# A change to a kernel

A Trainium2 kernel in raw Bass. Each change is traced through the code before it is run; then its result is given, and at the end why.

## The inputs

From the reference program:

~~~python
D_MODEL = 1024
BATCH = 1
SEQ = 512
DEPTH = 1
MIX_WIDTH = D_MODEL
POOL_WIDTH = D_MODEL // 4
POOL_WINDOWS = (2, 4, 8, 16)
POOL_GROUP = POOL_WIDTH // len(POOL_WINDOWS)
HEAD_DIM = 64
ATTN_WIDTH = MIX_WIDTH - POOL_WIDTH
N_HEADS = ATTN_WIDTH // HEAD_DIM
DILATED_CONFIGS = ((128, 1), (512, 4), (2048, 16))
BLOCK = 128
ROPE_THETA = 10000.0
IN_WIDTH = POOL_WIDTH + 3 * ATTN_WIDTH
_FF_RAW = -(-8 * D_MODEL // 3)
D_FF = ((_FF_RAW + 255) // 256) * 256
EPS = 1e-6
CHUNK = 64
Q_BLOCK = 128
H_DIFF = 4
H_FOX = 6
H_CHUNK = 6
N_PREV_CHUNKS = 8
REL_CLIP = 128
D_FF_2 = 2816
CONV_WIDTH = 3
PLE_DIM = 256
NEG_INF = -1e30
W_DIFF = H_DIFF * HEAD_DIM
W_FOX = H_FOX * HEAD_DIM
W_CHUNK = H_CHUNK * HEAD_DIM
MIX_WIDTH_2 = W_DIFF + W_FOX + W_CHUNK
IN_SIZES = (W_DIFF,) * 5 + (W_FOX,) * 3 + (H_FOX,) + (W_CHUNK,) * 3
IN_COLS = sum(IN_SIZES)
IN_SPLITS = tuple(int(c) for c in np.cumsum(IN_SIZES)[:-1])
_drawn_inputs = setup_inputs
def setup_inputs(seed=0):
    out = dict(first_inputs(seed))
    for name, value in second_inputs(seed + 1).items():
        if name != "x":
            out[name + "_2"] = value
    return out
def setup_inputs(seed=0):
    import zlib
    import numpy as np
    out = dict(_drawn_inputs(seed))
    spreads = {}
    factors = {'qk_gain_2': 3.888,
     'lam_params_2': 8.0,
     'subln_gain_2': 5.3,
     'rel_bias_2': 8.0,
     'conv_b_2': 6.306,
     'ln_ple_2': 38.568,
     'ln_ffn_2': 3.699}
    for name, (base, spread) in spreads.items():
        noise = np.random.default_rng([zlib.crc32(name.encode()), seed]).standard_normal(out[name].shape)
        drawn = base * np.exp(spread * noise) if base else spread * noise
        out[name] = __import__('jax').numpy.asarray(drawn.astype(out[name].dtype))
    for name, factor in factors.items():
        out[name] = (out[name] * factor).astype(out[name].dtype)
    return out
~~~

## The kernel

This version passes the check below. Parts that the changes do not touch are left out, as marked.

~~~python
from contextlib import ExitStack
import numpy as np
import concourse.bass as bass
from concourse import mybir
P = 128
S = 512
T = S // P
D = 1024
KB = D // P
FF = 2816
MT = FF // P
HD = 64
# ... lines 13 to 15 left out
RB = 2
CHUNK = KB * CW
QUARTER = CHUNK // 4
KIB = 1024
HALF = 256
# ... lines 21 to 46 left out
STRASSEN = 9
STEPS = 2 * STRASSEN
# ... lines 49 to 59 stand in the diff
    if i < STRASSEN:
        return ("P1", "P5", "P6", "P4")
    return ("P3", "P2", "P7") if i == STEPS - 1 else ("P2", "P3", "P7")
def steps_before(d, i):
    return 7 * STRASSEN * d + 4 * min(i, STRASSEN) + 3 * max(i - STRASSEN, 0)
def part_at(d, i, name):
    return steps_before(d, i) + order_of(d, i).index(name) + 1
def step_end(d, i):
# ... lines 68 to 75 stand in the diff
    shared = d and (i > 0 or k > 2)
    return 5 * STRASSEN * d + 3 * min(i, STRASSEN) + 2 * max(i - STRASSEN, 0) + k - shared
# ... lines 78 to 84 stand in the diff
    return SEVEN * p + (k + 4)
def gate_pieces_done(q, k):
# ... lines 87 to 92 left out
    first = [("post", 0), ("pre", 0), ("post", 1), ("pre", 1), ("hook", 0)]
# ... lines 94 to 113 left out
    return sum(w for _, w in columns(chunk))
# ... lines 115 to 143 left out
    elif kind in ("S", "exp", "N", "T", "E", "PV"):
        k = [i for i, c in enumerate(chunks) if c[0] in ATTENDED and s[1] in maps_of(c)][0]
    elif kind in ("N2", "mix", "T2"):
        k = [i for i, c in enumerate(chunks) if c == ("d", s[1])][0]
    elif kind in ("split", "split_lo", "split_rest"):
# ... lines 149 to 168 left out
        self.at, self.early = {}, early
# ... lines 170 to 180 left out
def mixer_plan(chunks, units, diff_maps, tables, outs, late):
    b = int(diff_maps > 0)
    slots, first = Slots({k for k, chunk in enumerate(chunks) if chunk[0] == "d"}), {}
# ... lines 184 to 190 left out
        first[k] = n
# ... lines 192 to 209 left out
    end = n
# ... lines 211 to 246 left out
    at = -1
    for n, (m, t) in enumerate(units):
        at = max(at + 1, ready[m // 2])
# ... lines 250 to 290 left out
def block1_plan():
# ... lines 292 to 294 left out
    late = [(("out", 0, 2), ("poolmix", 1)), (("out", 0, 3), None), (("out", 1, 2), None), (("out", 1, 3), None)]
    return chunks, units, mixer_plan(chunks, units, 0, {}, (0, 2, 4, 6), late)
def block2_plan():
# ... lines 298 to 305 left out
    late = [(("out", 0, 2), ("mixT", 1)), (("out", 1, 2), ("mixT", 1)), (("out", 0, 3), None), (("out", 1, 3), None)]
# ... lines 307 to 325 left out
def two_blocks_kernel(nc, A, out):
# ... lines 327 to 402 left out
        m.bank, m.returned, given = {}, {}, []
# ... lines 404 to 420 left out
    def down_slot(i):
        assert C_DOWN1 % 2 == C_DOWN2 % 2
        return (C_DOWN1 + i) % 2
# ... lines 424 to 428 left out
    def ring_free(mx, k):
        earlier = [j for j, at_ in mx.ring_at.items() if at_ == mx.ring_at[k] - 2]
# ... lines 431 to 442 left out
        first = (9, 7, 4, 0)[t]
        return slice(first, first + t + 1)
    with ExitStack() as ctx:
        def sb(name, shape, dt=F32):
            return ctx.enter_context(nc.sbuf_tensor(name, shape, dt))
# ... lines 448 to 453 stand in the diff
        w_hi = sb("w_hi", [P, 2, CHUNK], F32R)
# ... lines 455 to 479 left out
        arena_start = nc.sbuf_base - int(arena_kib * KIB)
        ps = ctx.enter_context(nc.psum_tensor("ps", [P, 8, 512], F32))
# ... lines 482 to 487 stand in the diff
        y_scaled = at("y_scaled", 60, [P, 2, D])
# ... lines 489 to 493 left out
        pT = at("pT", 92, [P, RB, S])
# ... lines 495 to 503 left out
        p1, p35, p5 = (at(name, kib, [P, 2, HALF]) for name, kib in (("p1", 88), ("p35", 90), ("p5", 92)))
        t_sums = [at(f"t_sum{i}", 20 + 4 * i, [P, KH, HALF]) for i in range(4)]
        t_hi = [at(f"t_hi{i}", kib, [P, KH, HALF], F32R) for i, kib in enumerate((60, 68, 76))]
        t_lo = [at(f"t_lo{i}", kib, [P, KH, HALF], F32R) for i, kib in enumerate((64, 72, 84))]
        t3_lo = at("t3_lo", 88, [P, KH, HALF], F32R)
        t4_hi = at("t4_hi", 98.5, [P, KH, HALF], F32R)
        t4_lo = [at(f"t4_lo{i}", kib, [P, KH // 2, HALF], F32R) for i, kib in enumerate((96, 106))]
# ... lines 511 to 517 stand in the diff
        mixT = at("mixT", 0, [P, KB, S])
        work = at("work", 16, [P, T, CW])
        vs = at("vs", 20, [P, 3, T, 2, P], F32R)
        out_hi = [[at(f"out_hi{b}{j}", kib, [P, RB, S], F32R) for j, kib in enumerate(((24, 58), (24, 20))[b])] for b in range(2)]
        out_lo = [[at(f"out_lo{b}{j}", kib, [P, RB, S], F32R) for j, kib in enumerate(((66, 62), (28, 36))[b])] for b in range(2)]
# ... lines 523 to 652 left out
        gate_rest = sem("gate_rest")
        t_sum2 = sem("t_sum2")
# ... lines 655 to 661 stand in the diff
        first_sums_lo = sem("first_sums_lo")
        rows_hi = sem("rows_hi")
        rows_lo = sem("rows_lo")
        row_sums = sem("row_sums")
        row_diffs = sem("row_diffs")
        down_part = sem("down_part")
        down_copied = sem("down_copied")
        down_summed = sem("down_summed")
        down_fixed = sem("down_fixed")
# ... lines 671 to 673 left out
        EARLY_PARTS = len(columns(mixers[1].chunks[0]))
        def by_cols(slot):
            return [w[:, slot, :].rearrange("p (k n) -> p k n", k=KB) for w in (w_raw, w_hi, w_lo)]
        def by_rows(slot):
            return [w[:, slot, :].rearrange("p (k n) -> p k n", k=RB) for w in (w_raw, w_hi, w_lo)]
# ... lines 679 to 688 left out
        TOK1, TOK2 = slice(0, HALF), slice(HALF, S)
# ... lines 690 to 767 left out
        def source_rows(src, j):
            at_ = 2 * OUT_ORDER[src[1]][j] if isinstance(src, tuple) else 2 * j
            return (src[0] if isinstance(src, tuple) else src)[:, bass.ds(at_, RB), :]
        def turned_rows(b, t):
            first = 2 * t if b else (4, 2, 4, 6)[t]
            return ps[:, first:first + 2, :].rearrange("p a (k n) -> p (a k) n", n=P)
# ... lines 774 to 790 stand in the diff
            j = i % STRASSEN
            return hid[:, RB * j:RB * j + RB, :]
        def diagonal_rows(i):
            return rows_of_step(i).rearrange("p k (h n) -> p (k h) n", n=HALF)[:, 0:4:3, :]
        def kept(n):
            first = (0, 8)[n]
            return hid[:, first:first + 7:2, TOK2].rearrange("p (a h) n -> p a h n", h=2)
        def halves(row):
            return row.rearrange("p (h n) -> p h n", n=HALF)
        def bank_of(name, a):
            return ps[:, BANKS[name][a], :]
        block = ctx.enter_context(nc.Block())
        @block.sync
        def _(sp):
            def load(c, slot, src, rows=False, first=False):
                if not first:
                    sp.wait_ge(lo_done, 4 * (c - 1))
                dst = (by_rows if rows else by_cols)(slot)[0]
                sp.dma_start(dst, src).then_inc(raw_in[slot], 16)
            def cols(w, col):
                return w.rearrange("(k p) n -> p k n", p=P)[:, :, bass.ds(col, CW)]
            def rows(w):
# ... lines 813 to 834 stand in the diff
                    load(c0 + j, (c0 + j) % 2, rows(w)[c], rows=True)
            def mixed_pairs(w, c0):
# ... lines 837 to 840 left out
                sp.wait_ge(lo_done, 4 * (c0 + 2 * WHOLE - 1))
                for half in range(2):
                    ks = slice(KH * half, KH * half + KH)
                    sp.dma_start(gate[:, ks, :], cols(w, CW * WHOLE)[:, ks, :]).then_inc(raw_gate[half], 16)
                sp.wait_ge(lo_done, 4 * (c0 + 2 * WHOLE))
                sp.dma_start(val, cols(w, CW * WHOLE + FF)).then_inc(raw_val, 16)
                with sp.Fori(1, N_MIXED) as q:
                    for half, (sem_, value) in enumerate(((gate_w_sums, 4 * q), (gate_w_lo, gate_pieces_done(q - 1, 2)))):
                        ks = slice(KH * half, KH * half + KH)
                        sp.wait_ge(sem_, value)
                        sp.dma_start(gate[:, ks, :], cols(w, CW * q + CW * WHOLE)[:, ks, :]).then_inc(raw_gate[half], 16)
                    sp.wait_ge(val_w_lo, 4 * q)
                    sp.dma_start(val, cols(w, CW * q + (CW * WHOLE + FF))).then_inc(raw_val, 16)
            def blocks(gate, up):
# ... lines 855 to 857 left out
                for e, w in enumerate((gate, up)):
                    sp.wait_ge(lo_done, 4 * (C_UP1 + e + 3))
                    sp.dma_start(by_cols((C_UP1 + e) % 2)[0], cols(w, 2 * CW)).then_inc(raw_block[e], 16)
                with sp.Fori(1, N_BLOCK // 2) as i:
                    for e, w in enumerate((gate, up)):
                        sp.wait_ge(piece_lo, round_done(2 * i + (e - 2)))
                        sp.wait_ge(w_sums, 8 * i + (4 * e - 4))
                        sp.dma_start(by_cols((C_UP1 + e) % 2)[0], cols(w, CW * i + 2 * CW)).then_inc(raw_block[e], 16)
            def load_projection(mx, n):
                c, (k, kb0, kbs) = mx.c0 + n, mx.loads[n]
                w = A["w_in_2" if mx.b else "w_in"][0].rearrange("(k p) n -> p k n", p=P)[:, kb0:kb0 + kbs, :]
                dst = projection_weights(mx, n)[0]
                if c >= 2:
                    sp.wait_ge(lo_done, 4 * (c - 1))
                at_ = 0
                for col, wide in columns(mx.chunks[k]):
                    sp.dma_start(dst[:, :, at_:at_ + wide], w[:, :, col:col + wide]).then_inc(raw_in[c % 2], 16)
                    at_ += wide
            def const(dst, src, **kw):
                sp.dma_start(dst, src, **kw).then_inc(const_in, 16)
# ... lines 878 to 921 left out
        def _(pool):
            chain = [0]
            def link(ins):
                chain[0] += 1
                ins.then_inc(pool_chain, 1)
                pool.wait_ge(pool_chain, chain[0])
# ... lines 928 to 959 left out
            def mixer(mx):
                own_n, own_d = mx.cnt.of[mx.steps[0]]["N"], 0
                for s in mx.orders["pool"]:
# ... lines 963 to 1003 left out
                    elif kind in ("widen", "mean", "pool_d"):
                        m = s[1]
                        u, d, spare = pool_u[:, m, :], pool_d[:, m, :], (pool_d[:, 1, :], pool_u[:, 0, :])[m]
                        if kind == "widen":
                            j = s[2]
                            dst, src = (spare, d)[j % 2], (u, spare, d, spare)[j]
# ... lines 1010 to 1029 left out
            def gate_sums(j, first=False):
# ... lines 1031 to 1039 left out
                pool.wait_ge(gate_w_sums, 4 * j + 2)
                pool.tensor_tensor(s4, a12, s2, ALU.subtract).then_inc(gate_w_sums, 1)
# ... lines 1042 to 1066 stand in the diff
                                          down_piece(w_hi, 0, name).bitcast(F32), ALU.subtract)
            def block_sums(j, e, first=False):
# ... lines 1069 to 1117 left out
            sources = []
            for col, wide in columns(mixers[1].chunks[0]):
                sources.append((slice(at_, at_ + wide), w[:, :, col:col + wide]))
                at_ += wide
# ... lines 1122 to 1138 stand in the diff
            for i in range(2):
                pool.dma_start(tables[:, i, :], A["rel_table"][:, i, :]).then_inc(table_in[i], 16)
# ... lines 1141 to 1143 left out
            link(pool.memset(tri[:, :], 1.0))
# ... lines 1145 to 1158 left out
            gate_sums(0, first=True)
            with pool.Fori(1, N_MIXED) as q:
# ... lines 1161 to 1174 stand in the diff
            def split_hi(c, slot, quarter, free):
                if quarter == 0:
                    act.wait_ge(raw_in[slot], raw_count(c))
                    if free is not None:
                        act.wait_ge(products_done, free)
                q = slice(QUARTER * quarter, QUARTER * quarter + QUARTER)
                act.activation(w_hi[:, slot, q], w_raw[:, slot, q], ACT.Copy).then_inc(hi_done, 1)
            def projection_hi(mx, n, piece):
# ... lines 1183 to 1191 left out
                act.activation(w_hi[:, slot, q], w_raw[:, slot, q], ACT.Copy).then_inc(hi_done, 2 + both)
# ... lines 1193 to 1197 left out
            def norm(b, post, g_y, hooks):
                for kind, t in norm_steps(b):
# ... lines 1200 to 1212 left out
                    elif kind == "turned":
                        act.wait_ge(h_turned, n + 1)
                        for part, done in turned_parts(b, t, half_hi, h_hi_done):
                            act.activation(h_hi[:, part, P * t:P * t + P], turned_rows(b, t)[:, part, :], ACT.Copy)\
                                .then_inc(done, 1)
                    elif kind == "hook" and t < len(hooks):
                        hooks[t]()
            def values_hi(mx, k, t):
                act.wait_ge(products_done, mx.cnt.of["proj", k, 1, t]["product"] + 1)
                if value_pair(mx, k) >= 3:
                    earlier = pair_map(mx, value_pair(mx, k) - 3) + 1
                    act.wait_ge(shared_filled, mx.cnt.of["PV", earlier]["shared"] + 1)
                act.activation(values(mx, k, t)[0], value_columns(t), ACT.Copy).then_inc(v_hi_done, 1)
            def mixer(mx):
                for s in mx.orders["act"]:
# ... lines 1228 to 1239 left out
                    elif kind == "turn":
# ... lines 1241 to 1245 left out
                        for i in range(2):
                            rows = head_rows(i)[0]
                            act.activation(ring[rows, tiles[i], :], ps[rows, bank, :], ACT.Copy,
                                           scale=turn_scale(mx, g, rows)).then_inc(turn_hi_done, 1)
                    elif kind == "copy":
                        tiles, turned = turn_of(mx, s[1], 0)[1], mx.cnt.of["turn", s[1], 0]["turn"]
                        act.wait_ge(turn_hi_done, 2 * (turned + 1))
                        for i in range(2):
                            rows, others = head_rows(i)
# ... lines 1255 to 1282 left out
                    elif kind == "PV":
                        act.wait_ge(shared_filled, of["shared"] + 1)
                        act.activation(tmp[0:HD, :], ps[HD:P, mx.bank[s], :], ACT.Copy).then_inc(pv_low_done, 1)
                    elif kind == "out_rows":
# ... lines 1287 to 1291 left out
                        act.activation(out_hi[mx.b][j][:, k, :], mixT[:, RB * c + k, :], ACT.Copy).then_inc(out_hi_done, 1)
# ... lines 1293 to 1305 left out
                    elif kind == "decay":
                        act.wait_ge(ft_zeroed, 1)
                        act.wait_ge(shared_filled, of["shared"] + 1)
                        act.activation(ft[0:6, :], ps[0:6, mx.bank[s], :], ACT.Copy).then_inc(ft_hi_done, 1)
            def early_negated_hi(half):
                if half == 0:
                    act.wait_ge(early_high, 16 * EARLY_PARTS)
# ... lines 1313 to 1315 left out
            def last_rows(src, j, c0, ready, free, last_free, last_ready=()):
                for s, v in ready:
                    act.wait_ge(s, v)
                sem_, value = free
                act.wait_ge(sem_, value)
                act.activation(st_hi[:, 0, :, :], source_rows(src, j), ACT.Copy).then_inc(st_hi_done, 1)
                for t in range(T):
                    split_hi(c0, c0 % 2, t, None)
                sem_, value = last_free
                act.wait_ge(sem_, value)
                for s, v in last_ready:
                    act.wait_ge(s, v)
                act.activation(st_hi[:, 1, :, 0:P], source_rows(src, j + 1)[:, :, 0:P], ACT.Copy).then_inc(last_rows_hi, 1)
                for t in range(T):
                    split_hi(c0 + 1, (c0 + 1) % 2, t, None)
# ... lines 1331 to 1342 stand in the diff
                    act.wait_ge(hid_done, MT * d + RB * (i % STRASSEN) + RB)
                    src = diagonal_rows(i) if i < STRASSEN else rows_of_step(i)[:, 1:2, TOK1]
                elif i < STRASSEN:
                    act.wait_ge(row_sums, STRASSEN * d + i + 1)
                    src = halves(rows_of_step(i)[:, 0, :])
                else:
                    act.wait_ge(row_diffs, STRASSEN * d + i - STRASSEN + 1)
                    src = row_diff[:, i % 2, :, :]
                if i >= 2:
                    act.wait_ge(down_part, quarters_free(d, i, A_QUARTER, range(first, end)))
                act.activation(row_quarters(st_hi, i, first, end), src, ACT.Copy).then_inc(rows_hi, 1)
            def first_copied(d):
                act.wait_ge(down_part, part_at(d, STRASSEN - 1, "P1"))
                for a in range(2):
# ... lines 1357 to 1362 stand in the diff
                    for sem_, value in slot_free[0:1]:
                        act.wait_ge(sem_, value)
                    down_high(d, i, "B11")
                    rows_high(d, i, 0)
# ... lines 1367 to 1377 stand in the diff
                    down_high(d, i, "T3")
                    rows_high(d, i, 1)
# ... lines 1380 to 1393 left out
            def block_swiglu():
                def hi(name, e):
                    act.activation(piece(w_hi, name, e), piece_source(name, e), ACT.Copy).then_inc(piece_hi, 1)
                def turned_hi(n):
                    act.activation(turned_sum(n)[0], t_sums[n - 1][:, :, :], ACT.Copy).then_inc(t_hi_done, 1)
                def copy(dst, name, e):
                    act.activation(dst[:, e, :], acc(name, e), ACT.Copy).then_inc(part_copied, 1)
# ... lines 1401 to 1447 left out
                def period(p, e, last=False):
# ... lines 1449 to 1470 left out
                    hi("S3", 1 - e)
                    if last:
# ... lines 1473 to 1479 stand in the diff
                        act.wait_ge(sum_done, sums_read(p, 2))
                        act.activation(late_gate, late_gate, ACT.Silu)
# ... lines 1482 to 1488 stand in the diff
                    act.wait_ge(part_done, parts_done(p, 7))
                    if e == 0:
# ... lines 1491 to 1499 left out
            def conv_swiglu(c0, g0, hid0):
                def tap(dst, m, src, col, sem_):
                    act.activation(dst[:, m, :], src, ACT.Identity, bias=conv_cols[:, 3, bass.ds(col, 1)],
                                   scale=conv_cols[:, 2, bass.ds(col, 1)]).then_inc(sem_, 1)
# ... lines 1504 to 1506 left out
                def hi(name):
                    act.activation(gate_piece(w_hi, name), gate_source(name), ACT.Copy).then_inc(gate_w_hi, 1)
# ... lines 1509 to 1511 left out
                def turned_hi(n):
                    act.wait_ge(t_sum2, n)
                    act.activation(t4_hi[:, :, :] if n == 4 else turned_sum2(n)[0], t_sums[n - 1][:, :, :], ACT.Copy).then_inc(t_hi_done2, 1)
                def copy(dst, name, e):
                    act.activation(dst[:, :], gate_acc(name, e), ACT.Copy).then_inc(gate_copied, 1)
                def whole_pair(i):
                    for q in range(4 if i else 0):
                        split_hi(2 * i + (c0 + 1), (c0 + 1) % 2, q, 4 * i + g0)
                    if i == 0:
                        act.wait_ge(small_turned, 1)
                        act.activation(pT[:, :, :], ps[:, 4:6, :], ACT.Copy).then_inc(pT_done, 1)
# ... lines 1523 to 1624 left out
                q = N_MIXED - 1
                mixed_pair(q, 1, last=True)
# ... lines 1627 to 1634 stand in the diff
                act.wait_ge(x_in[t], 16)
                mean_square(x[:, t, :], x_ss[:, t:t + 1]).then_inc(x_squared, 1)
                squared[1] += 1
            def first_high(t, half):
                act.wait_ge(h_turned if half else half_turned, t + 1)
                act.activation(h_hi[:, features(half), P * t:P * t + P], turned_rows(0, t)[:, features(half), :], ACT.Copy)\
# ... lines 1641 to 1698 left out
        def _(dve):
            chain = [0]
            def link(ins):
                chain[0] += 1
                ins.then_inc(dve_chain, 1)
                dve.wait_ge(dve_chain, chain[0])
# ... lines 1705 to 1769 left out
            def rows_of_projection(mx, s):
# ... lines 1771 to 1794 left out
                else:
# ... lines 1796 to 1799 left out
                    ins = dve.tensor_tensor(heads_of(work[:, t, :]), heads_of(bank[:, 0:CW]),
# ... lines 1801 to 1807 left out
            def lower_parts(mx, s, of):
# ... lines 1809 to 1811 left out
                for i, tile in enumerate(tiles):
                    rows, others = head_rows(i)
                    dve.wait_ge(turn_hi_done, 2 * of["turn"] + i + 1)
                    low = ring[others, tile, :] if key else ring[rows, tile + 2, :]
                    ins = dve.scalar_tensor_tensor(out=low, in0=ps[rows, bank, :],
# ... lines 1817 to 1825 left out
            def combine(mx, pair):
                bank = ps[:, mx.bank["PVd", pair], :].rearrange("p (n d) -> p n d", d=HD)
                dve.wait_ge(od_squared, pair + 1)
                sums = den_d[:, 2 * T * pair:2 * T * pair + 2 * T]
# ... lines 1830 to 1854 left out
                dve.tensor_tensor_reduce(out=prob[:, u % NPROB, 0:kn], in0=ps[:, mx.bank["S", m, t], 0:kn], in1=table, scale=-1.0,
                                         scalar=BIG, op0=ALU.add, op1=ALU.min, accum_out=neg_max[:, u % 8:u % 8 + 1])\
# ... lines 1857 to 1943 left out
            def last_rows(src, j, c0, st0, stage, d=None):
# ... lines 1945 to 1956 left out
                if d is not None:
                    add_kept(d, "P3", 1)
# ... lines 1959 to 1961 left out
                if d is not None:
# ... lines 1963 to 1978 stand in the diff
                    src = diagonal_rows(i) if i < STRASSEN else rows_of_step(i)[:, 1:2, TOK1]
                else:
                    src = halves(rows_of_step(i)[:, 0, :]) if i < STRASSEN else row_diff[:, i % 2, :, :]
                dve.wait_ge(rows_hi, rows_at(d, i, k + 1))
                dve.tensor_tensor(row_quarters(st_lo, i, first, end), src, row_quarters(st_hi, i, first, end).bitcast(F32),
# ... lines 1984 to 2001 stand in the diff
                        for a in range(2):
                            dve.tensor_tensor(first_two[:, a, :], bank_of("P6", a), first_copy[:, a, :], ALU.add)\
# ... lines 2004 to 2010 stand in the diff
                    rows_low(d, i, 1)
# ... lines 2012 to 2018 stand in the diff
                    dve.tensor_tensor(piece(w_lo, name, e), piece_source(name, e), piece(w_hi, name, e).bitcast(F32),
# ... lines 2020 to 2024 left out
                def token_sum(n):
                    dst = by_tiles(t_sums[n - 1][:, :, :])
                    if n == 2:
                        dve.wait_ge(t_sum, 1)
                        dve.tensor_tensor(dst, unsplit(1), by_tiles(t_sums[0][:, :, :]), ALU.subtract).then_inc(t_sum, 1)
# ... lines 2030 to 2157 left out
            def conv_swiglu(c0, g0):
# ... lines 2159 to 2186 left out
                def turned_lo(n):
                    dve.wait_ge(t_hi_done2, n)
                    if n == 4:
                        for i, low in enumerate(t4_lo):
                            ks = slice(2 * i, 2 * i + 2)
                            ins = dve.tensor_tensor(low[:, :, :], t_sums[3][:, ks, :], t4_hi[:, ks, :].bitcast(F32), ALU.subtract)
# ... lines 2193 to 2196 left out
                def token_sum(n):
                    t = t_sums[n - 1][:, :, :]
                    b11, b12, b21, b22 = ([tokens_of(h, half, tok).bitcast(F32) for h in (h_hi, h_lo)]
# ... lines 2200 to 2205 left out
                    ins = dve.tensor_tensor(t, t, more[1], ALU.add)
                    if len(less) > 1:
                        link(ins)
                        ins = dve.tensor_tensor(t, t, less[1], ALU.subtract)
# ... lines 2210 to 2359 left out
        def _(pe):
# ... lines 2361 to 2389 left out
            def own_bank(mx, s):
                if mx.returned[s]:
                    sem_, value = mx.returned[s]
# ... lines 2393 to 2434 left out
            def mixer(mx):
                for s in mx.orders["pe"]:
# ... lines 2437 to 2471 left out
                    elif kind == "poolproj":
                        k, m, part = s[1:]
# ... lines 2474 to 2679 left out
            def part(bank, name, e, rows_hi, rows_lo, first, count, weights=None):
# ... lines 2681 to 2870 left out
~~~

## The check

Each version is built for the chip and then run in the instruction-level simulator with its race detector on. The run must end, and the outputs must be finite and agree with the reference within bounds. A version can fail by a data race, a semaphore race, a deadlock, NaN or inf, wrong values, a read of memory that it has not written, or a refusal by the build. The simulator fills memory that was never written with NaN and refuses most reads of bytes that still belong to an earlier tile.

## Change 1, to the kernel above

~~~diff
--- before.py
+++ after.py
@@ -49,11 +49,13 @@
 PLAIN = MT // RB - STRASSEN
 LEFT, RIGHT = slice(0, 512), slice(512, 1024)
 BANKS = {"P1": (0, 2), "P2": (0, 2), "P6": (1, 3), "P3": (1, 3), "P5": (4, 6), "P7": (4, 6), "P4": (5, 7)}
-W_QUARTER = {"P1": 0, "P5": 1, "P6": 2, "P4": 3, "P2": 0, "P3": 1, "P7": 2}
+SUMMED = 4
+W_QUARTER = {"P1": 0, "P5": 1, "P6": 3, "P4": 2, "P2": 0, "P3": 1, "P7": 2}
 A_QUARTER = {"P1": 0, "P4": 1, "P6": 2, "P5": 3, "P2": 0, "P3": 1, "P7": 2}
 W_LOW = {"P1": 1, "P5": 2, "P6": 3, "P4": 3, "P2": 1, "P3": 1, "P7": 2}
 A_LOW = {"P1": 1, "P4": 1, "P5": 2, "P6": 2, "P2": 1, "P3": 2, "P7": 2}
-W_PIECES = {"B11": (0, 1), "T1": (1, 2), "T2": (2, 3), "T4": (3, 4), "T24": (2, 4), "B2": (0, 2), "T3": (2, 3)}
+W_PIECES = {"B11": (0, 1), "T1": (1, 2), "T2": (3, 4), "T4": (2, 3), "BT": (0, 2), "T24": (2, 4), "B2": (0, 2), "T3": (2, 3)}
+SUMS_OF = {"T1": 1, "BT": 1, "T2": 2, "T4": 3, "T24": 3, "T3": 1}
 def order_of(d, i):
     if i == 0:
         return (("P5", "P4", "P6", "P1"), ("P5", "P1", "P4", "P6"))[d]
@@ -68,8 +70,18 @@
     return steps_before(d, i + 1)
 def quarters_free(d, i, table, quarters):
     return max(part_at(d, i - 2, name) for name in order_of(d, i - 2) if table[name] in quarters)
+def down_place(i):
+    return (1, 0, 2, 3, 4, 5)[(i - 1) % 6] if i else 0
+def before_in_place(i):
+    earlier = [n for n in range(i) if down_place(n) == down_place(i)]
+    return earlier[-1] if earlier else None
 def weight_sums_at(d, i, k):
-    return 4 * STRASSEN * d + 3 * min(i, STRASSEN) + max(i - STRASSEN, 0) + k
+    return 3 * SUMMED * d + 3 * i + k
+def added_at(d, i, k):
+    def sums(n):
+        return 0 if n < SUMMED else 3 if n < STRASSEN else 1
+    same = [n for n in range(STEPS) if down_place(n) == down_place(i)]
+    return 16 * (d * sum(sums(n) for n in same) + sum(sums(n) for n in same if n < i) + k)
 def weights_hi_at(d, i, k):
     return 6 * STRASSEN * d + 4 * min(i, STRASSEN) + 2 * max(i - STRASSEN, 0) + k
 def weights_lo_at(d, i, k):
@@ -78,7 +90,8 @@
 def rows_at(d, i, k):
     return 2 * STEPS * d + 2 * i + k
 def raw_at(d, i):
-    return 16 * sum(1 if n < STRASSEN else 2 for e in range(d + 1) for n in range(i % 2, i + 1 if e == d else STEPS, 2))
+    same = [n for n in range(STEPS) if down_place(n) == down_place(i)]
+    return 16 * sum(1 if n < STRASSEN else 2 for e in range(d + 1) for n in same if e < d or n <= i)
 def round_done(j, k=SEVEN):
     return SEVEN * j + (k - 2)
 def parts_done(p, k):
@@ -448,6 +461,7 @@
         def sem(name):
             return ctx.enter_context(nc.semaphore(name))
         x = sb("x", [P, T, D])
+        h_start = nc.sbuf_base
         h_hi = sb("h_hi", [P, KB, S], F32R)
         h_lo = sb("h_lo", [P, KB, S], F32R)
         w_raw = sb("w_raw", [P, 2, CHUNK])
@@ -482,6 +496,7 @@
         def at(name, kib, shape, dt=F32):
             assert kib * KIB + int(np.prod(shape[1:])) * 4 <= arena_kib * KIB, name
             return nc.alloc_sbuf_tensor_at(name, shape, dt, offset=arena_start + int(kib * KIB))
+        h_raw = nc.alloc_sbuf_tensor_at("h_raw", [P, 4, 4, 512], F32, offset=h_start)
         hid = at("hid", 0, [P, MT, S])
         st_hi = at("st_hi", 44, [P, 2, RB, S], F32R)
         st_lo = at("st_lo", 52, [P, 2, RB, S], F32R)
@@ -511,7 +526,6 @@
         first_late_hi = at("first_late_hi", 36, [P, 2, KH, P], F32R)
         first_late_lo = at("first_late_lo", 40, [P, 2, KH, P], F32R)
         gate_p1, gate_p35, gate_p5 = (at(f"gate_p{n}", kib, [P, HALF]) for n, kib in ((1, 48), (35, 49), (5, 50)))
-        t_sum_w = [at(f"t_sum_w{i}", kib, [P, 3, 512]) for i, kib in enumerate((60, 68))]
         first_two = at("first_two", 74, [P, 2, 512])
         first_copy = at("first_copy", 78, [P, 2, 512])
         row_diff = at("row_diff", 104, [P, 2, 2, HALF])
@@ -655,7 +669,8 @@
         t_hi_done2 = sem("t_hi_done2")
         t_lo_done2 = sem("t_lo_done2")
         t_sum = sem("t_sum")
-        down_raw = [sem("down_raw0"), sem("down_raw1")]
+        down_raw = [sem(f"down_raw{n}") for n in range(6)]
+        down_added = [sem(f"down_added{n}") for n in range(6)]
         down_sums = sem("down_sums")
         down_hi = sem("down_hi")
         down_lo = sem("down_lo")
@@ -774,17 +789,18 @@
         def features(half):
             return slice(KH * half, KH * half + KH)
         def down_raw_of(i):
-            return by_rows(down_slot(i))[0]
+            n = down_place(i)
+            if n < 2:
+                return w_raw[:, down_slot(n), :].rearrange("p (k n) -> p k n", n=512)
+            return h_raw[:, n - 2, :, :]
+        def weight_sum_ready(d, i, k):
+            return (down_sums, weight_sums_at(d, i, k)) if i < SUMMED else (down_added[down_place(i)], added_at(d, i, k))
         def down_piece(w, i, name):
             first, end = W_PIECES[name]
             return w[:, down_slot(i), 512 * first:512 * end]
         def down_source(i, name):
-            if name == "B11":
-                return down_raw_of(i)[:, 0, LEFT]
-            if name == "B2":
-                return down_raw_of(i)[:, 1, :]
-            first, end = {"T1": (0, 1), "T2": (1, 2), "T4": (2, 3), "T24": (1, 3), "T3": (0, 1)}[name]
-            return t_sum_w[i % 2][:, first:end, :].rearrange("p k n -> p (k n)")
+            first, end = W_PIECES[name]
+            return down_raw_of(i)[:, first:end, :].rearrange("p k n -> p (k n)")
         def row_quarters(st, i, first, end):
             return st[:, i % 2, :, :].rearrange("p k (h n) -> p (k h) n", n=HALF)[:, first:end, :]
         def rows_of_step(i):
@@ -813,22 +829,25 @@
                 return w.rearrange("(j k p) n -> j p k n", p=P, k=RB)
             def down_loads(w, d, c0, slots_free):
                 for i in range(STEPS):
-                    src = rows(w)[i % STRASSEN]
+                    src, earlier = rows(w)[i % STRASSEN], before_in_place(i)
                     if i < 2:
                         for sem_, value in slots_free[i]:
                             sp.wait_ge(sem_, value)
+                    elif earlier is None:
+                        sp.wait_ge(down_part, part_at(d, 0, "P6"))
                     else:
-                        sp.wait_ge(down_sums, weight_sums_at(d, i - 1, 0))
-                        sp.wait_ge(down_lo, weights_lo_at(d, i - 2, 1))
-                    dst, done = down_raw_of(i), down_raw[down_slot(i)]
+                        sp.wait_ge(down_lo, weights_lo_at(d, earlier + 1, 0))
+                        if d and not earlier:
+                            sp.wait_ge(first_sums_lo, 1)
+                    dst, done = down_raw_of(i), down_raw[down_place(i)]
                     if i < STRASSEN:
-                        sp.dma_start(dst, src).then_inc(done, 16)
+                        sp.dma_start(dst.rearrange("p (k h) n -> p k (h n)", k=RB), src).then_inc(done, 16)
                     else:
-                        sp.dma_start(dst[:, 1, :], src[:, 1, :]).then_inc(done, 16)
-                        sp.dma_start(dst[:, 0, RIGHT], src[:, 0, RIGHT]).then_inc(done, 16)
+                        sp.dma_start(dst[:, 0:2, :].rearrange("p h n -> p (h n)"), src[:, 1, :]).then_inc(done, 16)
+                        sp.dma_start(dst[:, 2, :], src[:, 0, RIGHT]).then_inc(done, 16)
                 for n in range(PLAIN):
-                    sp.wait_ge(down_sums, weight_sums_at(d, STEPS - PLAIN + n + 1, 0))
-                    sp.wait_ge(down_lo, weights_lo_at(d, STEPS - PLAIN + n, 1))
+                    last = max(i for i in range(STEPS) if down_place(i) == n)
+                    sp.wait_ge(down_lo, weights_lo_at(d, last + 1, 0))
                     load(c0 + n, (c0 + n) % 2, rows(w)[STRASSEN + n], rows=True)
             def out_chunks(w, c0, b):
                 for j, c in enumerate(OUT_ORDER[b]):
@@ -1042,25 +1061,25 @@
                 pool.wait_ge(gate_w_lo, SEVEN * j + 2)
                 pool.tensor_tensor(s3, a11, a21, ALU.subtract).then_inc(gate_w_sums, 1)
             def down_sums_of(d, i):
-                t, raw = t_sum_w[i % 2], down_raw_of(i)
-                b11, b12, b21, b22 = raw[:, 0, LEFT], raw[:, 0, RIGHT], raw[:, 1, LEFT], raw[:, 1, RIGHT]
-                pool.wait_ge(down_raw[down_slot(i)], raw_at(d, i))
-                if i >= 2:
-                    pool.wait_ge(down_lo, weights_lo_at(d, i - 1, 0))
-                if i < STRASSEN:
-                    pool.tensor_tensor(t[:, 0, :], b12, b11, ALU.subtract).then_inc(down_sums, 1)
-                    pool.wait_ge(down_sums, weight_sums_at(d, i, 1))
-                    pool.tensor_tensor(t[:, 1, :], b22, t[:, 0, :], ALU.subtract).then_inc(down_sums, 1)
-                    pool.wait_ge(down_sums, weight_sums_at(d, i, 2))
-                    pool.tensor_tensor(t[:, 2, :], t[:, 1, :], b21, ALU.subtract).then_inc(down_sums, 1)
-                    return
-                pool.tensor_tensor(t[:, 0, :], b22, b12, ALU.subtract).then_inc(down_sums, 1)
-                pool.wait_ge(row_sums, STRASSEN * d + i - STRASSEN + 1)
-                if i >= STRASSEN + 2:
-                    pool.wait_ge(rows_lo, rows_at(d, i - 2, 2))
-                rows = rows_of_step(i)
-                pool.tensor_tensor(row_diff[:, i % 2, :, :], halves(rows[:, 1, :]), rows[:, 0:1, TOK1].to_broadcast([P, 2, HALF]),
-                                   ALU.subtract).then_inc(row_diffs, 1)
+                raw = down_raw_of(i)
+                pool.wait_ge(down_raw[down_place(i)], raw_at(d, i))
+                pool.tensor_tensor(raw[:, 1, :], raw[:, 1, :], raw[:, 0, :], ALU.add).then_inc(down_sums, 1)
+                pool.wait_ge(down_sums, weight_sums_at(d, i, 1))
+                pool.tensor_tensor(raw[:, 3, :], raw[:, 3, :], raw[:, 1, :], ALU.add).then_inc(down_sums, 1)
+                pool.wait_ge(down_sums, weight_sums_at(d, i, 2))
+                pool.tensor_tensor(raw[:, 2, :], raw[:, 2, :], raw[:, 3, :], ALU.add).then_inc(down_sums, 1)
+            def down_added_to(d, i, k):
+                raw, n = down_raw_of(i), down_place(i)
+                dst, src = ((1, 0), (3, 1), (2, 3))[k] if i < STRASSEN else (2, 1)
+                if k == 0:
+                    pool.wait_ge(down_raw[n], raw_at(d, i))
+                else:
+                    pool.wait_ge(down_added[n], added_at(d, i, k))
+                pool.dma_start(raw[:, dst, :], raw[:, src, :], accum_op=ALU.add).then_inc(down_added[n], 16)
+            def down_additions(d, i):
+                for n, k in ((i - 2, 2), (i - 1, 1), (i, 0)):
+                    if SUMMED <= n < STEPS and (n < STRASSEN or k == 0):
+                        down_added_to(d, n, k)
             def first_sums_low(name, count):
                 pool.wait_ge(down_hi, weights_hi_at(1, 0, count))
                 return pool.tensor_tensor(down_piece(w_lo, 0, name), down_source(0, name),
@@ -1122,17 +1141,19 @@
             pool.wait_ge(part_done, parts_done(N_BLOCK - 2, 2))
             down_sums_of(0, 0)
             pool.wait_ge(part_done, parts_done(N_BLOCK - 1, 1))
-            for i in range(1, STEPS):
+            for i in range(1, SUMMED):
                 down_sums_of(0, i)
-                if 3 <= i < 3 + EARLY_PARTS:
-                    part, src = sources[i - 3]
-                    if i == 3:
+            for i in range(SUMMED, STEPS):
+                down_additions(0, i)
+                if 5 <= i < 5 + EARLY_PARTS:
+                    part, src = sources[i - 5]
+                    if i == 5:
                         pool.wait_ge(hid_done, MT)
                         pool.wait_ge(down_part, step_end(0, 0))
                     pool.dma_start(early_hi[:, :, part], src).then_inc(early_high, 16)
-                if 12 <= i < 12 + EARLY_PARTS:
-                    part, src = sources[i - 12]
-                    if i == 12:
+                if 13 <= i < 13 + EARLY_PARTS:
+                    part, src = sources[i - 13]
+                    if i == 13:
                         pool.wait_ge(early_negated, 2)
                     pool.dma_start(early_lo[:, :, part], src, accum_op=ALU.add).then_inc(early_low, 16)
             norm(2, True)
@@ -1161,14 +1182,16 @@
                 gate_sums(q)
             pool.wait_ge(gate_part, SEVEN * (N_MIXED - 1) + 1)
             down_sums_of(1, 0)
-            first_sums_low("T2", 3)
-            first_sums_low("T4", 4).then_inc(first_sums_lo, 1)
+            first_sums_low("T4", 3)
+            first_sums_low("T2", 4).then_inc(first_sums_lo, 1)
             pool.wait_ge(gate_part, SEVEN * (N_MIXED - 1) + 5)
-            for i in range(1, STEPS):
+            for i in range(1, SUMMED):
                 down_sums_of(1, i)
                 if i == 2:
                     pool.wait_ge(gate_part, SEVEN * N_MIXED)
                     gain(6, gain_pre[:, :], "ln_ple_2")
+            for i in range(SUMMED, STEPS):
+                down_additions(1, i)
             norm(4, False)
         @block.scalar
         def _(act):
@@ -1331,12 +1354,14 @@
                 act.activation(st_hi[:, 1, :, P:S], source_rows(src, j + 1)[:, :, P:S], ACT.Copy).then_inc(st_hi_done, 1)
             def down_high(d, i, name):
                 if name in ("B11", "B2"):
-                    act.wait_ge(down_raw[down_slot(i)], raw_at(d, i))
+                    act.wait_ge(down_raw[down_place(i)], raw_at(d, i))
                 else:
-                    act.wait_ge(down_sums, weight_sums_at(d, i, {"T1": 1, "T2": 2, "T4": 3, "T3": 1}[name]))
+                    sem_, value = weight_sum_ready(d, i, SUMS_OF[name])
+                    act.wait_ge(sem_, value)
                 if i >= 2:
                     act.wait_ge(down_part, quarters_free(d, i, W_QUARTER, range(*W_PIECES[name])))
-                act.activation(down_piece(w_hi, i, name), down_source(i, name), ACT.Copy).then_inc(down_hi, 1)
+                act.activation(down_piece(w_hi, i, name), down_source(i, name), ACT.Copy)\
+                    .then_inc(down_hi, 2 if name in ("BT", "T24") else 1)
             def rows_high(d, i, k):
                 first, end = ((0, 2), (2, 4))[k] if i < STRASSEN else ((0, 1), (1, 3))[k]
                 if k == 0:
@@ -1357,6 +1382,12 @@
                     act.activation(first_copy[:, a, :], bank_of("P1", a), ACT.Copy).then_inc(down_copied, 1)
             def down_steps(d):
                 for i in range(1, STRASSEN):
+                    if i >= 2:
+                        down_high(d, i, "BT")
+                        rows_high(d, i, 0)
+                        rows_high(d, i, 1)
+                        down_high(d, i, "T24")
+                        continue
                     slot_free = {(0, 1): ((part_done, parts_done(N_BLOCK - 1, 1)), (part_done, parts_done(N_BLOCK - 1, 2)),
                                           (part_done, parts_done(N_BLOCK - 1, 3))),
                                  (1, 1): ((val_part, 2 * N_MIXED),) * 3}.get((d, i), ())
@@ -1367,11 +1398,11 @@
                     for sem_, value in slot_free[1:2]:
                         act.wait_ge(sem_, value)
                     down_high(d, i, "T1")
-                    down_high(d, i, "T2")
+                    down_high(d, i, "T4")
                     rows_high(d, i, 1)
                     for sem_, value in slot_free[2:3]:
                         act.wait_ge(sem_, value)
-                    down_high(d, i, "T4")
+                    down_high(d, i, "T2")
                 for i in range(STRASSEN, STEPS):
                     down_high(d, i, "B2")
                     rows_high(d, i, 0)
@@ -1473,7 +1504,7 @@
                         rows_high(0, 0, 1)
                     act.wait_ge(part_done, parts_done(p, 5))
                     if last:
-                        down_high(0, 0, "T2")
+                        down_high(0, 0, "T4")
                     else:
                         hi("A12", e)
                     if e == 0:
@@ -1482,7 +1513,7 @@
                     act.wait_ge(part_done, parts_done(p, 6))
                     copy(p35, "B", 1 - e)
                     if last:
-                        down_high(0, 0, "T4")
+                        down_high(0, 0, "T2")
                     else:
                         act.wait_ge(w_sums, 4 * p + 11)
                         hi("S4", e)
@@ -1627,8 +1658,8 @@
                 act.wait_ge(gate_part, SEVEN * q + 7)
                 act.activation(ps[:, 1, TOK1], gate_acc("A", 1), ACT.Copy).then_inc(gate_rest, 1)
                 second_tap(q, q + WHOLE)
+                down_high(1, 0, "T4")
                 down_high(1, 0, "T2")
-                down_high(1, 0, "T4")
                 second_value(q, q + WHOLE)
                 silu(q + WHOLE, 1)
             def first_square(t):
@@ -1963,16 +1994,16 @@
                     dve.wait_ge(down_part, part_at(d, STEPS - 1, "P7"))
                     for a in range(2):
                         seven = halves(bank_of("P7", a))
-                        dve.tensor_tensor(halves(bank_of("P4", a)), seven, kept(0)[:, a], ALU.add)
-                        dve.tensor_tensor(seven, seven, kept(1)[:, a], ALU.add).then_inc(down_fixed, 1)
+                        dve.tensor_tensor(halves(bank_of("P4", a)), seven, kept(0)[:, a], ALU.subtract)
+                        dve.tensor_tensor(seven, kept(1)[:, a], seven, ALU.subtract).then_inc(down_fixed, 1)
             def add_kept(d, name, a):
                 dve.wait_ge(down_part, part_at(d, STEPS - 1, name))
                 bank = halves(bank_of(name, a))
-                dve.tensor_tensor(bank, bank, kept(0)[:, a], ALU.add).then_inc(down_fixed, 1)
+                dve.tensor_tensor(bank, bank, kept(0)[:, a], ALU.subtract).then_inc(down_fixed, 1)
             def down_low(d, i, name):
-                dve.wait_ge(down_hi, weights_hi_at(d, i, {"B11": 1, "T1": 2, "T24": 4, "B2": 1, "T3": 2}[name]))
+                dve.wait_ge(down_hi, weights_hi_at(d, i, {"B11": 1, "T1": 2, "BT": 2, "T24": 4, "B2": 1, "T3": 2}[name]))
                 dve.tensor_tensor(down_piece(w_lo, i, name), down_source(i, name), down_piece(w_hi, i, name).bitcast(F32),
-                                  ALU.subtract).then_inc(down_lo, 1)
+                                  ALU.subtract).then_inc(down_lo, 2 if name == "BT" else 1)
             def rows_low(d, i, k):
                 first, end = ((0, 2), (2, 4))[k] if i < STRASSEN else ((0, 1), (1, 3))[k]
                 if k == 0:
@@ -1984,18 +2015,30 @@
                                   ALU.subtract).then_inc(rows_lo, 1)
             def rows_summed(d, i):
                 early, late = rows_of_step(i)[:, 0, TOK1], rows_of_step(i)[:, 0, TOK2]
-                link(dve.tensor_tensor(late, late, rows_of_step(i)[:, 1, TOK2], ALU.add))
+                link(dve.tensor_tensor(late, late, rows_of_step(i)[:, 1, TOK2], ALU.subtract))
                 dve.tensor_tensor(early, late, early, ALU.subtract).then_inc(row_sums, 1)
+            def rows_added(d, i):
+                rows = rows_of_step(i)
+                if i >= STRASSEN + 2:
+                    dve.wait_ge(rows_lo, rows_at(d, i - 2, 2))
+                dve.tensor_tensor(row_diff[:, i % 2, :, :], halves(rows[:, 1, :]), rows[:, 0:1, TOK1].to_broadcast([P, 2, HALF]),
+                                  ALU.add).then_inc(row_diffs, 1)
             def down_steps(d, start):
                 for i in range(start, STRASSEN):
-                    down_low(d, i, "B11")
+                    down_low(d, i, "BT" if i >= 2 else "B11")
                     rows_low(d, i, 0)
                     rows_summed(d, i)
-                    down_low(d, i, "T1")
+                    if i < 2:
+                        down_low(d, i, "T1")
                     rows_low(d, i, 1)
                     down_low(d, i, "T24")
                 for i in range(STRASSEN, STEPS):
+                    if i == STRASSEN:
+                        dve.wait_ge(row_sums, STRASSEN * d + STRASSEN)
+                        rows_added(d, i)
                     down_low(d, i, "B2")
+                    if i + 1 < STEPS:
+                        rows_added(d, i + 1)
                     if i == STRASSEN + 1:
                         dve.wait_ge(down_part, part_at(d, STRASSEN - 1, "P6"))
                         dve.wait_ge(down_copied, 2 * d + 2)
@@ -2004,7 +2047,7 @@
                                 .then_inc(down_summed, 1)
                         for a in range(2):
                             dve.wait_ge(down_summed, 4 * d + 1 + a)
-                            dve.tensor_tensor(kept(0)[:, a], halves(bank_of("P5", a)), halves(first_two[:, a, :]), ALU.add)\
+                            dve.tensor_tensor(kept(0)[:, a], halves(first_two[:, a, :]), halves(bank_of("P5", a)), ALU.subtract)\
                                 .then_inc(down_summed, 1)
                     rows_low(d, i, 0)
                     down_low(d, i, "T3")
@@ -2012,7 +2055,7 @@
                     if i == STRASSEN + 2:
                         dve.wait_ge(down_part, part_at(d, STRASSEN - 1, "P4"))
                         for a in range(2):
-                            dve.tensor_tensor(kept(1)[:, a], halves(first_two[:, a, :]), halves(bank_of("P4", a)), ALU.subtract)
+                            dve.tensor_tensor(kept(1)[:, a], halves(first_two[:, a, :]), halves(bank_of("P4", a)), ALU.add)
             def block_swiglu():
                 def lo(name, e, count):
                     dve.wait_ge(piece_hi, count)
~~~

### Trace

1. Hunks in order.
   - Tables: `W_QUARTER` swaps P6 and P4, `W_PIECES` swaps T2 and T4 and adds BT; `SUMMED` and `SUMS_OF` are new.
   - Counts: `down_place`, `before_in_place`, `added_at`; changed `weight_sums_at`, `raw_at`.
   - Memory: `h_raw` over `h_hi`/`h_lo`; `t_sum_w` removed.
   - Semaphores: six `down_raw`, six `down_added`.
   - Helpers: `down_raw_of`, `weight_sum_ready`, `down_source`.
   - SP: `down_loads` over six places, plus plain loads.
   - Pool: in-place sums for steps 0..3, accumulating DMAs from step 4, early projection loads moved to 5 and 13, T4 low before T2 low.
   - ACT: BT and T24 in one go from step 2; T4 before T2 elsewhere.
   - DVE: signs of `kept`, `rows_summed`, final fixes; `rows_added` taken from Pool.

2. Does the algebra survive the signs? The old sums are T1=b12-b11, T2=b22-T1, T4=T2-b21. Negating b12 and b21 gives T1'=-(b11+b12), T2'=b22+b11+b12, T4'=T2'+b21. The new raw slots hold b11, b12, b21, b22; the additions (1,0), (3,1), (2,3) produce -T1', T2', T4'. The matching A has its second K half negated: S1=A21-A22 (`late` minus row 1), S2=S1-A11. `rows_added` makes A12+S2 and A22+S2, the negatives of S4' and S3'.

3. Product signs follow. P1, P6, P2 keep their sign; P5 (T1 negated), P4 (A22 unnegated), P3 and P7 (row_diff negated) flip. The second column of C' is negated. `kept(0)`=U2-P5 equals U2+P5'; `kept(1)`=U2+P4 equals U2-P4'. C12=P3-kept0, C22=P7-kept0, C21=kept1-P7. All agree with the printed operations, and P4's bank reads `seven` before `seven` is overwritten. Each operation has one PSUM input, as the Trainium skill's PSUM page requires.

4. Late raw layout: slots 0,1 get `src[:, 1, :]`=b21,b22 and slot 2 gets b12. The addition (2,1) gives b12+b22, which is T3'. B2=(0,2) and T3=(2,3) fit. The load views below `STRASSEN` are [P,2,1024] over four 512 columns, matching the source.

5. Places: steps 0..17 give 0,1,0,2,3,4,5,1,0,2,3,4,5,1,0,2,3,4. `raw_at(0,8)` sums steps 0,2,8 = 48; `raw_at(0,14)` = 80 with its two DMAs. `added_at(0,8,1)`=16, `added_at(0,14,1)`=64, and d=1 starts place 0 at 64. The increments at place 0 are none for steps 0 and 2, three for 8, one for 14. `weight_sums_at` is 12d+3i+k, three per step for four steps.

6. Could two additions share a semaphore in flight? k=1 waits `added_at(d, i, 1)`, k=2 waits for 2. The next step's k=0 waits its raw load, which SP issues after `down_lo` of the earlier step, whose T24 or T3 high copy waited the full addition count. That meets the DMA page's demand for the whole completion count before dependent bytes are touched. GpSimd is also the engine that the skill's DMA page names for accumulation.

7. Raw reuse. Load 2 waits step 0 lows; in d=1 two DVE lows plus `first_sums_lo`, which covers Pool's T4/T2 lows. Load 7 waits step 1, load 8 step 2, load 9 step 3, load 17 step 11. Plain loads wait for steps 14 and 13 at places 0 and 1. The readers B11, T1, T4, T2, BT, T24, B2, T3 on ACT all precede the corresponding lows through `down_hi`.

8. Is there a Pool cycle? Iteration 4 issues (4,0); 5 issues (4,1),(5,0); 6 issues (4,2),(5,1),(6,0). Iteration 10 issues (8,2),(10,0), the latter needing step 4's lows, whose additions were issued by iteration 6. Iteration 14 needs step 8, finished being added at iteration 10. Iteration 17 needs step 11. No cycle appears.

9. Do ACT and DVE match counts? From step 2 BT adds 2 and T24 adds 2 to `down_hi`, totalling 4; lows BT 2 plus T24 1 total 3. For steps 0 and 1 the third copy is T4 in region 2 and the fourth T2 in region 3, so the region guards of `slot_free` stay with their bytes. `quarters_free` reads the updated table: BT waits P1/P5, T24 waits P6/P4. `rows_high(d,i,1)` waits `row_sums`, issued after BT low and first row low, both already fed.

10. `rows_added`: step 9 waits all nine row sums. Step 10 is made after B2 of step 9; step 11 after B2 of step 10, waiting rows_lo of step 9, already issued by DVE itself. ACT's earlier read of the same `row_diff` half precedes those lows. `kept` lies in TOK2 of even rows 0..14, while `rows_added` reads row 0 only in TOK1; row 1 is an odd row. Disjoint.

11. `h_raw` is 4·4·512·4=32768 bytes, exactly `h_hi` 16384 plus `h_lo` 16384. The first loads at places 2..5 wait `part_at(d, 0, "P6")`. Are the gate/up matmuls finished then? TensorE completes matmuls in program order, but for d=0 P1 follows P6 and the PE interleaving is left out. The printed ACT order makes T2 high before waiting part 7, so this cannot be settled; no printed line puts a reader after P6. For d=1 P6 is last in step 0.

12. Early loads: iterations 5.. and 13..17 allow five parts. The exact `EARLY_PARTS` is left out, and four slices would fit. `early_negated` at 13 instead of 12 only leaves more additions issued first.

13. The signs, counts and reuse waits all close. The riskiest new access is the SP load into `h_raw`, ordered by the `down_part` wait at P6 of step 0. The remaining doubt is the unseen PE order and the part count. The forecast is a pass.

Verdict before the run: it passes the check (chance of passing: 77 in 100).

### Result

The version passed the check. It also gave the right result on a Trainium2 chip.

## Why change 1 passed

A near version failed with a data race:

~~~text
RaceCondition: Single-core race (core 0)
WRITE(w_hi) without proper synchronization with prior op READ(w_hi) which is PE instruction #2986, but this WRITE is only synchronized with PE instructions through #2984.
Prior Instruction I-10211 :  PE Matmult out=[dt.float32@ps_set+512:[[4096, 128], [1, 256]]] in=[dt.float32r@h_lo_set+2304:[[4096, 128], [1, 256]], dt.float32r@w_hi_set+3584:[[4096, 128], [1, 128]]] start_tensor_calc=False stop_tensor_calc=False tile_size=(128, 128) tile_position=(0, 0) 
[cut]
~~~

From that version to this one:

~~~diff
--- before.py
+++ after.py
@@ -1183,6 +1183,6 @@
             pool.wait_ge(gate_part, SEVEN * (N_MIXED - 1) + 1)
             down_sums_of(1, 0)
-            first_sums_low("T2", 3)
-            first_sums_low("T4", 4).then_inc(first_sums_lo, 1)
+            first_sums_low("T4", 3)
+            first_sums_low("T2", 4).then_inc(first_sums_lo, 1)
             pool.wait_ge(gate_part, SEVEN * (N_MIXED - 1) + 5)
             for i in range(1, SUMMED):
@@ -1399,9 +1399,9 @@
                         act.wait_ge(sem_, value)
                     down_high(d, i, "T1")
-                    down_high(d, i, "T2")
+                    down_high(d, i, "T4")
                     rows_high(d, i, 1)
                     for sem_, value in slot_free[2:3]:
                         act.wait_ge(sem_, value)
-                    down_high(d, i, "T4")
+                    down_high(d, i, "T2")
                 for i in range(STRASSEN, STEPS):
                     down_high(d, i, "B2")
@@ -1505,5 +1505,5 @@
                     act.wait_ge(part_done, parts_done(p, 5))
                     if last:
-                        down_high(0, 0, "T2")
+                        down_high(0, 0, "T4")
                     else:
                         hi("A12", e)
@@ -1514,5 +1514,5 @@
                     copy(p35, "B", 1 - e)
                     if last:
-                        down_high(0, 0, "T4")
+                        down_high(0, 0, "T2")
                     else:
                         act.wait_ge(w_sums, 4 * p + 11)
@@ -1659,6 +1659,6 @@
                 act.activation(ps[:, 1, TOK1], gate_acc("A", 1), ACT.Copy).then_inc(gate_rest, 1)
                 second_tap(q, q + WHOLE)
+                down_high(1, 0, "T4")
                 down_high(1, 0, "T2")
-                down_high(1, 0, "T4")
                 second_value(q, q + WHOLE)
                 silu(q + WHOLE, 1)
~~~

The easy place to break is the block-1 handover of `w_hi` from the gate/up products to the down products. The change moves T2 to columns 1536 to 2047 of a slot, `"T2": (3, 4)`, and T4 to 1024 to 1535, `"T4": (2, 3)`. The guards follow the bytes being released, not the names. In `down_steps` the third copy runs after `slot_free[1:2]`, the fourth only after `slot_free[2:3]`. For (0, 1) these are `parts_done(N_BLOCK - 1, 2)` and `parts_done(N_BLOCK - 1, 3)`. Step 0 has the same pattern with `parts_done(p, 5)` and `parts_done(p, 6)`. This version issues T4 third and T2 fourth, so the last quarter is written after the later wait.

The near version kept T2 third. Its message reports a write of `w_hi` ordered only through PE #2984 while #2986 reads `w_hi_set+3584`. 3584 = 2048 + 1536, which is slot 1, last quarter: T2's new place. The message does not name the writing copy; likely it is T2 of step 0 or step 1 of block 1. `C_DOWN1` is left out, so which of the two stays open. For (1, 1) all three guards are equal, so that order alone cannot expose it.

The rule comes from the message and the code: a write must be ordered after the last PE read of those bytes.

The trace in hindsight. Step 9 decided it: T4 is the third copy "in region 2" and T2 the fourth "in region 3", so the guards stay with their bytes. That is the near version's fault, closed. Step 13 nevertheless named the load into `h_raw` as the riskiest access. Recounted and correct: `raw_at(0, 8)` = 48, `raw_at(0, 14)` = 80, `added_at(0, 14, 1)` = 64, `h_raw` at 32768 bytes, and three `down_lo` increments per step for steps 2 to 8 (steps 9 to 17 give two, from B2 and T3). Step 11 rested on left-out PE lines and step 12 on an unseen `EARLY_PARTS`. The passing check settles both for the simulator, and the separate chip run gave the right result.

To carry over. When a change moves pieces to other columns of a buffer that is still being released part by part, match each copy's new byte range to the wait before it, and reorder the copies where a later release guards those bytes.
